# A change to a kernel

A Trainium2 kernel in Tile. Each change is traced through the code before it is run; then its result is given, and at the end why.

## The inputs

From the reference program:

~~~python
D_MODEL = 1024
BATCH = 1
SEQ = 2048
DEPTH = 1
DEC_BATCH = 8
DEC_SEQ = 16
PAST_LEN = 1024
CHUNK = 64
Q_BLOCK = 128
D_MIX = D_MODEL
SB_WIDTH = D_MIX // 2
SB_HEAD_DIM = 64
SB_HEADS = SB_WIDTH // SB_HEAD_DIM
HG_WIDTH = D_MIX - SB_WIDTH
HG_HEAD_DIM = 128
HG_HEADS = HG_WIDTH // HG_HEAD_DIM
SPLIT_WIDTHS = [SB_WIDTH] * 4 + [HG_WIDTH] * 4
D_IN = sum(SPLIT_WIDTHS)
DEEPNORM_ALPHA = (2 * DEPTH) ** 0.25
DEEPNORM_BETA = (8 * DEPTH) ** -0.25
LN_EPS = 1e-5
RMS_EPS = 1e-6
kernel_name = "stickbreak_hgrn2_deepnorm_stream_step"
_first_inputs = setup_inputs
_narrow_inputs = setup_inputs
~~~

The reference program's inputs, by name, type and shape:

~~~text
x_prompt: float32 [1, 2048, 1024]
x_sample: float32 [8, 16, 1024]
cache_k: float32 [1, 8, 8, 1024, 64]
cache_v: float32 [1, 8, 8, 1024, 64]
state_s: float32 [1, 8, 4, 128, 128]
w_in: float32 [1, 1024, 4096]
w_out: float32 [1, 1024, 1024]
lb_logits: float32 [2, 512]
hgrn_norm_g: float32 [1, 512]
ln_g: float32 [1, 1024]
ln_b: float32 [1, 1024]
~~~

## The kernel

This version passes the check below. Parts that the changes do not touch are left out, as marked.

~~~python
from contextlib import ExitStack
import numpy as np
import concourse.bass as bass
import concourse.tile as tile
from concourse import mybir
from concourse._compat import with_exitstack
F32 = mybir.dt.float32
F32R = mybir.dt.float32r
U8 = mybir.dt.uint8
AF = mybir.ActivationFunctionType
ALU = mybir.AluOpType
PSUM = bass.MemoryType.PSUM
DRAM = bass.MemoryType.DRAM
P = 128
DM = 1024
KT = DM // P
T = 2048
NB, TS = 8, 16
PAST = 1024
H, DH = 8, 64
HG, DG = 4, 128
ALPHA = 2.0 ** 0.25
LN_EPS = 1e-5
RMS_EPS = 1e-6
LEVELS = (1, 2, 4, 8, 16, 32, 64)
BLK = 16
TW = 384
TX = T + P
CW = 512
PASSES = ((0, 4), (4, 6), (6, 8))
HRATE = 1.0
SRATE = 0.95
CRATE = 2
ORATE = 0.9
QA, KA, VA, GA, QH, FH, IH, GH = (512 * i for i in range(8))
def constants():
    i = np.arange(P)
    s, t = i[:, None], i[None, :]
    x = s ^ t
    lev = np.stack([(s < t) & (x >= m) & (x < 2 * m) for m in LEVELS], 1)
    f = lambda a: np.ascontiguousarray(a, dtype=np.float32)
    c = {
        "ident": f(s == t),
        "ntri": f(np.where(t < s, 0.0, -2.0 ** 66)),
        "levels": f(lev),
        "tri16": f(np.arange(TS)[None, :] < (i % TS)[:, None]),
        "hmask": f((i // TS)[:, None] == np.arange(H)[None, :]),
    }
    return c
@with_exitstack
def stream_step_kernel(ctx: ExitStack, tc: tile.TileContext, x_prompt, x_sample, cache_k, cache_v, state_s,
# ... lines 52 to 56 left out
    mm, act, dve, pool, dma = nc.tensor.matmul, nc.scalar, nc.vector, nc.gpsimd, nc.sync
    ALLOC = lambda name, bufs=1, **k: tc.tile_pool(name=name, bufs=bufs, **({} if "space" in k and k["space"] == DRAM
                                                                             else {"reuse_waits": "tile"}), **k)
    f32 = lambda ap: ap.bitcast(F32)
    cst = ctx.enter_context(ALLOC("cst"))
    scr = ctx.enter_context(ALLOC("scr", space=DRAM))
    ident = cst.tile([P, P], F32, name="ident")
    dma.dma_start(ident, ident_d)
    identr = cst.tile([P, P], F32R, name="identr")
    ntri = cst.tile([P, P], F32R, name="ntri")
    lev = cst.tile([P, len(LEVELS), P], U8, name="lev")
    hmask = cst.tile([P, H], F32, name="hmask")
    qT_d = scr.tile([4, 2, P, TX], F32, name="qT_d")
    kT_d = scr.tile([4, 2, P, TX], F32, name="kT_d")
    gT_d = scr.tile([4, P, TX], F32, name="gT_d")
    vs_d = scr.tile([P, 512], F32, name="vs_d")
    v_d = scr.tile([TX, H, P], F32, name="v_d")
    mx_d = [scr.tile([P, TX], F32, name=f"mx_d{e}") for e in range(KT)]
    nhalf = cst.tile([P, 4], F32, name="nhalf")
    pool.memset(nhalf, -0.5)
    vecs = cst.tile([P, 12], F32, name="vecs")
    lb = cst.tile([P, HG], F32, name="lb")
    oml = cst.tile([P, HG], F32, name="oml")
    ng = vecs[:, 8:12]
    def copy(eng, dst, src):
        if eng is act:
            act.copy(dst, src)
        elif eng is pool:
            pool.tensor_scalar(dst, src, 1.0, None, ALU.mult)
        else:
            eng.tensor_copy(dst, src)
    def split(eng_hi, eng_lo, hi, lo, src):
        copy(eng_hi, hi, src)
        eng_lo.tensor_tensor(lo, src, f32(hi), ALU.subtract)
    late = []
    def defer(fn, n=2):
        late.append([n, fn])
    def tick():
        for d in late:
            d[0] -= 1
        while late and late[0][0] <= 0:
            late.pop(0)[1]()
    def rsqrt(dst, src, scale, eps):
        pool.tensor_scalar(dst, src, scale, eps, ALU.mult, ALU.add)
        pool.tensor_tensor(dst, dst, nhalf[:, :dst.shape[1]], ALU.pow)
    def bc(ap, n):
        return ap.unsqueeze(2).to_broadcast([ap.shape[0], ap.shape[1], n])
    LZ = 3
    LS = 2
    SB = 2 * LZ + 2
    PB = 4
    GO = 1
# ... lines 109 to 111 left out
    for job, (h, g0, g1) in enumerate(jobs):
# ... lines 113 to 118 left out
    NU = len(units)
    NS = 90
    HOLD = 1
    MG = 1
    SH0 = pool
    SH1 = dve
    KE = pool
    WE = dve
    SE = dve
    Ks, Vs, Qs, Gs, Os, U = {}, {}, {}, {}, {}, {}
    todo = {}
    later, later2, later3 = [], [], []
    def at(step, fn):
        todo.setdefault(max(step, -LZ - 9), []).append(fn)
    def load_k(job, i):
        h, g0, g1 = jobs[job]
        c = (g1 - 1) // 4 - i
        if c < 0:
            return
        if i == 0:
            Ks[job] = (wn if job == 0 else stk).tile([P, T], F32R, name="kst", tag="kst" if job else "wh")
        p, o = h // 2, (h % 2) * DH
        cs = slice(c * 1024, min((c + 1) * 1024, g1 * 256))
        for r in range(2):
            dma.dma_start(f32(Ks[job])[r * DH:(r + 1) * DH, cs], kT_d[p][r, o:o + DH, cs])
    def load_v(job, i):
        h, g0, g1 = jobs[job]
        c = (g1 - 1) // 4 - i
        if c < 0:
            return
        if i == 0:
            Vs[job] = stk.tile([P, 16, P], F32R, name="vst", tag="vst")
        b0, b1 = c * 8, min((c + 1) * 8, g1 * 2)
        dma.dma_start(f32(Vs[job])[:, b0:b1], v_d[b0 * P:b1 * P, h, :].rearrange("(b p) c -> p b c", p=P))
    def load_q(h, g):
        p, o = h // 2, (h % 2) * DH
        if h == g == 0:
            Qs["pre"] = wn.tile([P, 2, 2, 512], F32R, name="qr", tag="wl")
        q = Qs["pre"][:, g] if h == 0 and g < 2 else qk.tile([P, 2, 512], F32R, name="qr", tag="qr")
        cs = slice(g * 512, (g + 1) * 512)
        for r in range(2):
            dma.dma_start(f32(q)[r * DH:(r + 1) * DH], qT_d[p][:, o:o + DH, cs].rearrange("a d t -> d a t"))
        Qs[(h, g)] = q
    hg_ctx, wn_ctx = ExitStack(), ExitStack()
    wn = wn_ctx.enter_context(ALLOC("wn", side="right"))
    with ExitStack() as ph:
        E = lambda *a, **k: ph.enter_context(ALLOC(*a, **k))
        R = lambda *a, **k: hg_ctx.enter_context(ALLOC(*a, side="right", **k))
        hp = R("hp", 2)
        hw = R("hw", 2)
        stp = R("stp")
        xt = E("xt")
        wp = E("wp", 2)
        xr = E("xr", 2)
        ev = E("ev", 2)
        st = [[stp.tile([P, P], F32, name=f"st{h}_{j}") for j in range(3)] for h in range(HG)]
        pp = E("pp", 2, space=PSUM)
        pt = R("pt", 2, space=PSUM)
        psc = R("psc", 2, space=PSUM)
        pho = R("pho", 2, space=PSUM)
        x_s = x_sample.rearrange("b t d -> (b t) d")
        TILES = {0: [(0, 384), (384, 384), (768, 384)], 1: [(0, 384), (384, 384), (768, 256)]}
        def tok0(half, t):
            return T if half == 0 and t >= 1024 else half * 1024 + t
        def spans(half, t0, n):
            if half == 0 and t0 + n > 1024:
                return [(0, t0, 1024 - t0), (1024 - t0, T, t0 + n - 1024)]
            return [(0, half * 1024 + t0, n)]
        A = [(KA, 0), (QA, 0), (VA, 0), (GA, 0), (VA, 2), (KA, 1), (QA, 1), (GA, 1),
             (KA, 2), (QA, 2), (GA, 2), (KA, 3), (QA, 3), (GA, 3)]
        order = []
        for half in range(2):
# ... lines 191 to 197 left out
        wide = lambda sec: sec in (VA, IH)
        loads = []
        for i, (half, sec, j) in enumerate(order):
# ... lines 201 to 204 left out
        def load_raw(upto):
            while nload[0] < len(loads) and nload[0] < upto:
                i, c = loads[nload[0]]
                half, sec, j = order[i]
                c0 = sec + (j + c) * P
                r = wp.tile([P, KT, P], F32, name="wr", tag="wr")
                dma.dma_start(r, w_in[0][:, c0:c0 + P].rearrange("(k p) c -> p k c", p=P))
                raws[(i, c)] = r
                nload[0] += 1
# ... lines 214 to 217 left out
        def split_w(i):
            if i >= len(order):
                return
            w = wide(order[i][1])
            m = 2 if w else 1
            hi = (wn if w else wp).tile([P, KT, m * P], F32R, name="wh", tag="wh", bufs=1 if w else 2)
            lo = (wn if w else wp).tile([P, KT, m * P], F32R, name="wl", tag="wl", bufs=1 if w else 2)
            for c in range(m):
                load_raw(first_load[i] + c + 1)
                r = raws.pop((i, c))
                for k in range(0, KT, 4):
                    split(act, dve if i == 0 and k else pool, hi[:, k:k + 4, c * P:(c + 1) * P],
                          lo[:, k:k + 4, c * P:(c + 1) * P], r[:, k:k + 4])
            wts[i] = hi, lo
        xT = {}
        xraw = {}
        def load_x(half, b):
            if b >= (9 if half == 0 else 8) or (half, b) in xraw:
                return
            r = xr.tile([P, DM], F32, name=f"x{half}_{b}", tag="x")
            t = tok0(half, b * P)
            dma.dma_start(r, x_s if t == T else x_prompt[0, t:t + P, :])
            xraw[(half, b)] = r
        def prep_x(half, i):
            t0, n = TILES[half][i]
            xh = xt.tile([P, KT, TW], F32R, name="xh", tag=f"xh{i}")
            xl = xt.tile([P, KT, TW], F32R, name="xl", tag=f"xl{i}")
            xT[i] = xh, xl
            for b in range(t0 // P, (t0 + n) // P):
                load_x(half, b)
                load_x(half, b + 1)
                r = xraw[(half, b)]
                for k4 in range(2):
                    ps = pt.tile([P, 4, P], F32, name="xT", tag="pt")
                    for k in range(4):
                        c = (k4 * 4 + k) * P
                        nc.tensor.transpose(ps[:, k], r[:, c:c + P], ident)
                    o = b * P - t0
                    dst = lambda z: z[:, k4 * 4:k4 * 4 + 4, o:o + P]
                    split(act, dve, dst(xh), dst(xl), ps)
                    yield
        def pe_T(i, o, n, w):
            (wh, wl), (xh, xl) = w, xT[i]
            for k in range(KT):
                mm(o, wh[:, k], xh[:, k, :n], start=k == 0, stop=False)
                mm(o, wh[:, k], xl[:, k, :n], start=False, stop=False)
                mm(o, wl[:, k], xh[:, k, :n], start=False, stop=k == KT - 1)
                if k in (2, 5):
                    yield
        def pe_N(i, o, b, w):
            (wh, wl), (xh, xl) = w, xT[i]
            ts = slice(b * P, (b + 1) * P)
            for k in range(KT):
                mm(o, xh[:, k, ts], wh[:, k], start=k == 0, stop=False)
                mm(o, xh[:, k, ts], wl[:, k], start=False, stop=False)
                mm(o, xl[:, k, ts], wh[:, k], start=False, stop=k == KT - 1)
                if k == 3:
                    yield
        def silu_to(dst, o, n, scalar=None):
            sg = ev.tile([P, TW], F32, name="sg", tag="sg", bufs=1)
            act.activation(sg[:, :n], o, AF.Sigmoid)
            if scalar is None:
                dve.tensor_tensor(dst, o, sg[:, :n], ALU.mult)
            else:
                dve.scalar_tensor_tensor(dst, o, scalar, sg[:, :n], ALU.mult, ALU.mult)
        def evac_T(half, sec, j, i, o, n, hg):
# ... lines 284 to 290 left out
            elif sec == GH:
                silu_to(hg["g"][:, t0:t0 + n], o, n, ng[:, j:j + 1])
            else:
                e = ev.tile([P, TW], F32, name="ev", tag="ev")
                if sec == GA:
                    silu_to(e[:, :n], o, n)
                    out = [(gT_d[j], e)]
                else:
                    e2 = ev.tile([P, 2, TW], F32R, name="e2", tag="e2", bufs=3)
                    eh, el = e2[:, 0], e2[:, 1]
                    split(act, dve, eh[:, :n], el[:, :n], o)
                    d = (qT_d if sec == QA else kT_d)[j]
                    out = [(d[0], f32(eh)), (d[1], f32(el))]
                    if sec == KA:
                        act.copy(e[:, :n], o)
                for a, c, m in spans(half, t0, n):
                    for d, r in out:
                        defer(lambda d=d, r=r, a=a, c=c, m=m: dma.dma_start(d[:, c:c + m], r[:, a:a + m]))
                if sec == KA:
                    return (half, j, t0, n, e)
        def k_natural(half, j, t0, n, e):
            nb = n // P
            ps = pt.tile([P, 4, P], F32, name="kn", tag="pt")
            for b in range(nb):
                nc.tensor.transpose(ps[:, b], e[:, b * P:(b + 1) * P], ident)
            kn = ev.tile([P, 3, P], F32, name="kn", tag="kn")
            act.copy(kn[:, :nb], ps[:, :nb])
            defer(lambda: k_store(half, j, t0, n, kn))
        def k_store(half, j, t0, n, kn):
            for hh in range(2):
                src = kn[:, :, hh * DH:(hh + 1) * DH]
                for a, c, m in spans(half, t0, n):
                    b0, bn = a // P, m // P
                    if c == T:
                        for bb in range(NB):
                            dma.dma_start(k_sample[0, bb, 2 * j + hh], src[bb * TS:(bb + 1) * TS, b0])
                    else:
                        dma.dma_start(k_prompt[0, 0, 2 * j + hh, c:c + m].rearrange("(b p) d -> p b d", p=P),
                                      src[:, b0:b0 + bn])
        def evac_N(half, sec, j, i, b, o, hg):
            t = TILES[half][i][0] + b * P
            if sec == IH:
                for c in range(2):
                    dve.tensor_copy(hg[c][:, t // P], o[:, c * P:(c + 1) * P])
                return
            vt = ev.tile([P, 256], F32, name="vt", tag="kn")
            vs = ev.tile([P, 4, 2, DH], F32R, name="vs", tag="e2", bufs=3)
            o4 = o.rearrange("t (h d) -> t h d", d=DH)
            if tok0(half, t) < T:
                split(act, dve, vs[:, :, 0], vs[:, :, 1], o4)
            act.copy(vt, o)
            defer(lambda: v_store(j, tok0(half, t), vt, vs))
        def v_store(j, r0, vt, vs):
            if r0 < T:
                dma.dma_start(v_d[r0:r0 + P, 2 * j:2 * j + 4], f32(vs).rearrange("t h a d -> t h (a d)"))
            v3 = vt.rearrange("t (h d) -> t h d", d=DH)
            if r0 == T:
                dma.dma_start(vs_d[:, j * P:j * P + 256], vt)
            if r0 == T:
                for bb in range(NB):
                    dma.dma_start(v_sample[0, bb, 2 * j:2 * j + 4].rearrange("h t d -> t h d"),
                                  v3[bb * TS:(bb + 1) * TS])
            else:
                dma.dma_start(v_prompt[0, 0, 2 * j:2 * j + 4, r0:r0 + P].rearrange("h t d -> t h d"), v3)
        def hgrn(half, h, hg, t0, nch):
            n = nch * P
            smp = half == 0 and t0 + n > 1024
            npr = nch - 1 if smp else nch
            c0 = t0 // P
            q, f, g = (hg[a][:, t0:t0 + n] for a in "qfg")
            iv = lambda c: hg["i"][:, c0 + c]
            ch = lambda a, c: a[:, c * P:(c + 1) * P]
            if smp:
                s0 = xr.tile([P, NB, P], F32, name="s0", tag="x")
                dma.dma_start(s0, state_s[0, :, h].rearrange("b d e -> d b e"))
            kS = hw.tile([P, TW], F32, name="kS", tag="kS")[:, :n]
            dve.tensor_scalar(kS, f, -1.0, 1.0, ALU.mult, ALU.add)
            sc = hw.tile([P, 3, P], F32, name="sc", tag="sc")
            yield
            def scores(k):
                ps = psc.tile([P, 4, P], F32, name="ps", tag="ps")
                for c in range(k):
                    mm(ps[:, c], ch(kS, c), ch(q, c), start=True, stop=True)
                return ps[:, :k]
            ps = scores(nch)
            dve.tensor_tensor(sc[:, :nch], ps, ident.unsqueeze(1).to_broadcast([P, nch, P]), ALU.mult)
            dve.tensor_tensor(q, q, f, ALU.mult)
            yield
            tot = f
            tot16 = None
            for li, m in enumerate(LEVELS):
                k = nch if m < TS else npr
                if m < BLK:
                    ps = scores(k)
                    dve.copy_predicated(sc[:, :k], lev[:, li:li + 1].to_broadcast([P, k, P]), ps)
                else:
                    ps = psc.tile([P, 4, P], F32, name="ps", tag="ps")
# ... lines 388 to 399 left out
                nt = hw.tile([P, TW // 2 // m], F32, name=f"tot{m}", tag=f"tot{m}")[:, :nn // (2 * m)]
# ... lines 401 to 404 left out
                yield
            pk = pt.tile([P, 4, P], F32, name="pk", tag="pt")
            for c in range(nch):
                nc.tensor.transpose(pk[:, c], ch(kS, c), ident)
            kN = hw.tile([P, 3, P], F32, name="kN", tag="kN")
            act.copy(kN[:, :nch], pk[:, :nch])
            if smp:
                qz = xr.tile([P, NB, P], F32, name="qz", tag="x")
                pool.memset(qz, 0.0)
                for b in range(NB):
                    pool.tensor_copy(qz[:, b, b * TS:(b + 1) * TS], ch(q, npr)[:, b * TS:(b + 1) * TS])
            yield
            po = pho.tile([P, 4, P], F32, name="po", tag="po")
            pu = pt.tile([P, 4, P], F32, name="pu", tag="pt")
            for c in range(npr):
                mm(pu[:, c], kN[:, c], iv(c), start=True, stop=True)
            olds = []
            tmp = hw.tile([P, 2, P], F32, name="stt", tag="stt")
            cur = st[h][(c0 // 3 + 3 * half) % 3]
            for c in range(npr):
                olds.append(cur)
                new = tmp[:, c] if c < npr - 1 else st[h][(c0 // 3 + 3 * half + 1) % 3]
                if half == 0 and c0 + c == 0:
                    dve.tensor_copy(new, pu[:, c])
                else:
                    dve.scalar_tensor_tensor(new, cur, tot[:, c:c + 1], pu[:, c], ALU.mult, ALU.add)
                cur = new
            yield
            for c in range(npr):
                only = half == 0 and c0 + c == 0
                mm(po[:, c], sc[:, c], iv(c), start=True, stop=only)
# ... lines 436 to 442 left out
            ms = hw.tile([P, 4], F32, name="ms", tag="ms")
            sq = hw.tile([P, P], F32, name="sq", tag="sq", bufs=1)
# ... lines 445 to 447 left out
            rs = hw.tile([P, 4], F32, name="rs", tag="rs")
            rsqrt(rs[:, :nch], ms[:, :nch], 1.0 / DG, RMS_EPS)
            yield
            on = hw.tile([P, 3, P], F32, name="on", tag="on", bufs=1)
            dve.tensor_tensor(on[:, :nch], po[:, :nch], bc(rs[:, :nch], P), ALU.mult)
            yield
            pq = pt.tile([P, 4, P], F32, name="pq", tag="pt")
            for c in range(nch):
                nc.tensor.transpose(pq[:, c], on[:, c], ident)
            mo = hw.tile([P, 3, P], F32, name="mo", tag="mo")
            dve.tensor_tensor(mo[:, :nch], pq[:, :nch], g.rearrange("p (c t) -> p c t", t=P), ALU.mult)
            mf = mo.rearrange("p c t -> p (c t)")
            for a, c, m in spans(half, t0, n):
                defer(lambda a=a, c=c, m=m: dma.dma_start(mx_d[4 + h][:, c:c + m], mf[:, a:a + m]), 2)
            if half == 1 and t0 + n == 1024:
                dma.dma_start(s_prompt[0, 0, h], st[h][(c0 // 3 + 3 * half + 1) % 3])
            if smp:
                yield
                iz = qz
                pool.tensor_tensor(iz, iv(npr).unsqueeze(1).to_broadcast([P, NB, P]), bc(hmask, P), ALU.mult)
                yield
                for b in range(NB):
                    if b % 4 == 0:
                        pb = psc.tile([P, 4, P], F32, name="pb", tag="ps")
                        mm(pb, kN[:, npr], iz[:, b:b + 4], start=True, stop=True)
                    o = npr * P // TS + b
                    dve.scalar_tensor_tensor(s0[:, b], s0[:, b], tot16[:, o:o + 1], pb[:, b % 4], ALU.mult, ALU.add)
                defer(lambda: dma.dma_start(s_sample[0, :, h].rearrange("b d e -> d b e"), s0), 2)
        def small():
            levf = xr.tile([P, NB, P], F32, name="levf", tag="x")[:, :len(LEVELS)]
            dma.dma_start(levf, levels_d)
            dma.dma_start(hmask, hmask_d)
            vraw = cst.tile([12, P], F32, name="vraw")
            dma.dma_start(vraw[0:8, :], lb_logits.rearrange("r (h p) -> (r h) p", p=P))
            dma.dma_start(vraw[8:12, :], hgrn_norm_g[0].rearrange("(h p) -> h p", p=P))
            nt_raw = xr.tile([P, P], F32, name="nt_raw", tag="x")
            dma.dma_start(nt_raw, ntri_d)
            pool.tensor_copy(lev, levf)
            copy(pool, identr, ident)
            copy(pool, ntri, nt_raw)
            pv = pt.tile([P, 512], F32, name="pv", tag="pt")
            nc.tensor.transpose(pv[:, :12], vraw, ident[:12, :12])
            dve.tensor_copy(vecs, pv[:, :12])
            mx = cst.tile([P, HG], F32, name="lbmx")
            ee = cst.tile([P, 2, HG], F32, name="lbe")
            den = cst.tile([P, HG], F32, name="lbd")
            dve.tensor_tensor(mx, vecs[:, 0:4], vecs[:, 4:8], ALU.max)
            for r in range(2):
                dve.tensor_tensor(ee[:, r], vecs[:, 4 * r:4 * r + 4], mx, ALU.subtract)
            act.activation(ee, ee, AF.Exp)
            dve.tensor_tensor(den, ee[:, 0], ee[:, 1], ALU.add)
            dve.reciprocal(den, den)
            dve.tensor_tensor(lb, ee[:, 0], den, ALU.mult)
            dve.tensor_scalar(oml, lb, -1.0, 1.0, ALU.mult, ALU.add)
        chains = []
        credit = [0.0]
        def step_chain():
            if not chains:
                return False
            g = chains.pop(0)
            done = next(g[1], 0) == 0
            if not done:
                chains.insert(min(1, len(chains)), g)
            return True
        RATE = HRATE
        prep = []
        def run_prep(n):
            while prep and n:
                if next(prep[0], 0) == 0:
                    prep.pop(0)
                else:
                    n -= 1
        def weave(rate):
            tick()
            run_prep(1)
            credit[0] = min(credit[0] + rate, 2.0)
            while credit[0] >= 1.0 and step_chain():
                credit[0] -= 1.0
        def drain(upto):
            while any(c[0] <= upto for c in chains):
                step_chain()
                tick()
        def gen1(g):
            for _ in g:
                yield 1
# ... lines 533 to 536 left out
        prep.extend(gen1(prep_x(0, i)) for i in range(3))
        run_prep(2)
        split_w(0)
        hgs = {}
        ihs = {}
        for i, (half, sec, j) in enumerate(order):
            hg = None
            if sec == IH:
                drain(4 * half + j - 2)
                for c in range(2):
                    ihs[j + c] = hp.tile([P, 9, P], F32, name="hi", tag="hi", bufs=3)
                hg = [ihs[j], ihs[j + 1]]
            elif sec in (FH, QH, GH):
                if sec == FH:
                    drain(4 * half + j - 2)
                    hgs[j] = {a: hp.tile([P, 3 * TW], F32, name=f"h{a}", tag=f"h{a}") for a in "qfg"}
# ... lines 553 to 564 left out
            for ti, (t0, n) in enumerate(TILES[half]):
                if wide(sec):
                    for b in range(n // P):
                        ps = pp.tile([P, 512], F32, name="pj", tag="pj")
# ... lines 569 to 573 left out
                else:
                    ps = pp.tile([P, 512], F32, name="pj", tag="pj")
# ... lines 576 to 598 left out
        for _ in range(4):
            tick()
    with ExitStack() as ph:
        E = lambda *a, **k: ph.enter_context(ALLOC(*a, **k))
# ... lines 603 to 610 left out
        tri16 = fix.tile([P, TS], F32, name="tri16")
        dma.dma_start(tri16, tri16_d)
        NK = 4
        keeps = [fix.tile([P, CW + 1], F32, name=f"keep{i}") for i in range(NK)]
        for t in keeps:
            pool.memset(t[:, CW:CW + 1], 1.0)
        SC = DH ** -0.5
        cnt = [0]
        def new_keep(ks):
            cnt[0] += 1
            return ks[cnt[0] % len(ks)]
        def scan(kp, wd, carry, pr):
            kr = kp[:, CW - wd:CW + 1][:, ::-1]
            dve.tensor_tensor_scan(pr[:, CW - wd:CW + 1][:, ::-1], kr, kr, carry, ALU.mult, ALU.bypass)
        def load_g(h, g):
            gt = qk.tile([P, 512], F32, name="gt", tag="gt", bufs=3)
            for r in range(2):
                dma.dma_start(gt[r * DH:(r + 1) * DH],
                              gT_d[h // 2][(h % 2) * DH:(h % 2 + 1) * DH, g * 512:(g + 1) * 512])
            Gs[(h, g)] = gt
        for job, (h, g0, g1) in enumerate(jobs):
            n0 = first[job] - LZ
            for i in range(2):
                if job:
                    at(n0 - 5 + 2 * i, lambda j=job, i=i: load_k(j, i))
                at(n0 + i if job else -99, lambda j=job, i=i: load_v(j, i))
            for g in range(g0 // 2, g1 // 2):
                n1 = first[(h, g)] - LZ
                if job:
                    at(n1 - 4, lambda h=h, g=g: load_q(h, g))
                at(n1 + GO, lambda h=h, g=g: load_g(h, g))
        def width(u, j):
            job, G, lo, hi, top, bot = units[u]
            h = jobs[job][0]
            return min(hi, (2 * G + j + 1) * P) - lo
        def z_part(u, j):
            if u >= NU:
# ... lines 648 to 651 left out
            z = pz.tile([P, CW], F32, name="z", tag="pz")
# ... lines 653 to 658 left out
            s = row.tile([P, CW], F32, name="s", tag="s", bufs=SB)
# ... lines 660 to 666 left out
        def s_part(u, j):
            if u >= NU or u < 0:
                return
            job, G, lo, hi, top, bot = units[u]
            h = jobs[job][0]
            wd = width(u, j)
            s, kp = U[(u, j)]
            pr = row.tile([P, CW + 1], F32, name="pr", tag="pr", bufs=PB)
            scan(kp, wd, 1.0 if top else U[(u - 1, j)][1], pr)
            pool.tensor_tensor(s[:, :wd], s[:, :wd], pr[:, CW - wd + 1:CW + 1], ALU.mult)
            U[(u, j)] = [s, pr[:, CW - wd:CW - wd + 1]]
        pend_c = []
        hold = [0]
        def t_part(u, i):
# ... lines 681 to 688 left out
            pt_ = pw.tile([P, 512], F32, name="wt", tag="pw")
            th = wtp.tile([P, 512], F32R, name="wh", tag="wh")
            tl = wtp.tile([P, 512], F32R, name="wl", tag="wl")
# ... lines 692 to 698 left out
            def c_part():
                if diag:
                    Os[(h, G)] = pa.tile([P, 512], F32, name="po", tag="po")
                o = Os[(h, G)][:, :256]
                v = Vs[job]
                for ii in range(2):
                    q = slice(P if diag and ii == 1 else 0, 256)
                    x = slice(256 * ii, 256 * ii + q.stop - q.start)
                    mm(o[:, q], v[:, kb + ii], th[:, x], start=diag and ii == 0, stop=False)
                    mm(o[:, q], v[:, kb + ii], tl[:, x], start=False, stop=kb == 0 and ii == 1)
                if kb == 0:
                    return (h, G)
            pend_c.append(c_part)
        def flush_c():
            r = pend_c.pop(0)() if pend_c else None
            if r:
                finish(*r)
                hold[0] = HOLD
        def finish(h, G):
# ... lines 718 to 720 left out
            mg = qk.tile([P, 256], F32, name="mg", tag="mg")
            gate = lambda: dve.tensor_tensor(mg, po[:, :256], gt[:, g0:g0 + 256], ALU.mult)
            t1 = qk.tile([DH, 256], F32, name="t1", tag="t1")
            mo = qk.tile([DH, 256], F32, name="mo", tag="mo", bufs=3)
# ... lines 725 to 733 left out
            def store():
                dma.dma_start(mx_d[h // 2][r:r + DH, G * 256:(G + 1) * 256], mo)
                done.add((h, G))
            defer(store, 4 + MG)
        def sample_init():
            for r, (q, k) in enumerate(((qsh, ksh), (qsl, ksl))):
                dma.dma_start(f32(q), qT_d[:, r, :, T:].rearrange("a p t -> p a t"))
                dma.dma_start(f32(k), kT_d[:, r, :, T:].rearrange("a p t -> p a t"))
            dma.dma_start(vs, vs_d)
            dma.dma_start(gs, gT_d[:, :, T:].rearrange("a p t -> p a t"))
            for t in qbd:
                pool.memset(f32(t), 0.0)
            yield
        kraws, vraws = {}, {}
        def load_ks(b, c):
            if b >= NB:
                return
            t = skr.tile([P, 4, H, DH], F32, name="kr", tag="kr", bufs=2)
            dma.dma_start(t, cache_k[0, b, :, c * CW:(c + 1) * CW].rearrange("h (p j) d -> p j h d", j=4))
            kraws[(b, c)] = t
        def load_vs(b, c, jh):
            t = sk.tile([P, H, 2, DH], F32, name="vr", tag="vr", bufs=2)
            dma.dma_start(t, cache_v[0, b, :, c * CW:(c + 1) * CW].rearrange(
                "h (p j) d -> p h j d", j=4)[:, :, 2 * jh:2 * jh + 2])
            vraws[(b, c, jh)] = t
        rows = {}
        Q = lambda t, p: t[:, p * P:(p + 1) * P]
        def sample_k(b, c):
            qh_, ql_ = qbd
            cs = slice(b * TS, (b + 1) * TS)
            if c == 1:
# ... lines 765 to 769 left out
                sn = sk.tile([P, P], F32, name="sn", tag="sn")
# ... lines 771 to 773 left out
            def z_add(p, kh, kl):
                mm(zs, Q(qh_, p), kh, start=p == 0, stop=False)
                mm(zs, Q(qh_, p), kl, start=False, stop=False)
                mm(zs, Q(ql_, p), kh, start=False, stop=p == 3)
            ks_ = []
            for p in range(4):
                pk = px.tile([P, 4, P], F32, name="pk", tag="px")
                for j in range(4):
                    nc.tensor.transpose(pk[:, j], kr[:, j, 2 * p:2 * p + 2].rearrange("p h d -> p (h d)"), ident)
                kh = sk.tile([P, 4, P], F32R, name="kh", tag="kh", bufs=4)
                kl = sk.tile([P, 4, P], F32R, name="kl", tag="kl", bufs=4)
# ... lines 785 to 789 left out
            zs = px.tile([P, 4, P], F32, name="zs", tag="px")
# ... lines 791 to 794 left out
            s = sk.tile([P, CW], F32, name="ss", tag="ss", bufs=2)
# ... lines 796 to 799 left out
            if c == 1:
                zn = px.tile([P, 512], F32, name="zn", tag="px")[:, :TS]
# ... lines 802 to 809 left out
        def row_keep(s, wd, name):
            kp = skeeps[name]
            SE.tensor_scalar(kp[:, CW - wd:CW], s, -1.0, 1.0, ALU.mult, ALU.add)
            return kp
        def row_scan(kp, wd, carry):
            pr = sk.tile([P, CW + 1], F32, name="spr", tag="spr", bufs=2)
            scan(kp, wd, carry, pr)
            return pr
        def w_t(w, nj):
            pt_ = px.tile([P, 4, P], F32, name="swt", tag="px")
            for j in range(nj):
                nc.tensor.transpose(pt_[:, j], w[:, j], ident)
            wt_ = sk.tile([P, 4, P], F32, name="swT", tag="swT", bufs=2)
            copy(act, wt_[:, :nj], pt_[:, :nj])
            return wt_
        so = {}
        def sample_r(b, c):
# ... lines 827 to 833 left out
            if c == 1:
                pn = row_scan(kn, P, 1.0)
                rows["carry"] = pn[:, CW - P:CW - P + 1]
                wn = sk.tile([P, 1, P], F32, name="swn", tag="swn")
# ... lines 838 to 843 left out
            w = sk.tile([P, 4, P], F32, name="sw", tag="sw", bufs=2)
# ... lines 845 to 848 left out
        def sample_v(b, c):
# ... lines 850 to 855 left out
            if c == 1:
                so[b] = ps1.tile([P, 512], F32, name="so", tag="so")
# ... lines 858 to 867 left out
        def sample_o(b):
            om = sk.tile([P, 4, P], F32, name="om", tag="om")
# ... lines 870 to 872 left out
            pse = px.tile([P, 4, P], F32, name="pse", tag="px")
            for p in range(4):
                nc.tensor.transpose(pse[:, p], om[:, p], ident)
            def gate():
                for a in range(2):
                    for p in range(4):
                        r, q = slice(a * DH, (a + 1) * DH), (2 * p + a) * TS
                        dve.tensor_tensor(ms_[r, p, b * TS:(b + 1) * TS], pse[r, p, q:q + TS],
                                          gs[r, p, b * TS:(b + 1) * TS], ALU.mult)
            later.append(gate)
            yield
        def all_samples():
            yield from sample_init()
            load_vs(0, 1, 0)
            load_vs(0, 1, 1)
            yield
            seq = [(b, c) for b in range(NB) for c in (1, 0)]
            for n in range(len(seq) + 3):
                live = []
                if n >= 3 and seq[n - 3][1] == 0:
                    live.append(sample_o(seq[n - 3][0]))
                for lag, stage in ((2, sample_v), (1, sample_r), (0, sample_k)):
                    if 0 <= n - lag < len(seq):
                        live.append(stage(*seq[n - lag]))
                while live:
                    live = [g for g in live if next(g, 0) is None]
                    yield
            for p in range(4):
                dma.dma_start(mx_d[p][:, T:], ms_[:, p])
        done = set()
        credit = [0.0]
        def run_later():
            now = later[:]
            later[:], later2[:], later3[:] = later2[:], later3[:], []
            for fn in now:
                fn()
        def run_steps(n0, n1, guest, rate):
            for n in range(n0, n1):
                for fn in todo.pop(n, []):
                    fn()
                for i in range(2):
                    run_later()
                    s_part(n + LS, i)
                    if 0 <= n < NU:
                        t_part(n, i)
                    if n >= -LZ:
                        z_part(n + LZ, i)
                    if hold[0]:
                        hold[0] -= 1
                    elif pend_c:
                        while len(pend_c) > 2 or n >= NU and pend_c:
                            flush_c()
                            if hold[0]:
                                break
                    tick()
                    if n >= -LZ:
                        credit[0] += rate
                    while credit[0] >= 1:
                        next(guest, None)
                        credit[0] -= 1
        def last_chains():
            while step_chain():
                yield
# ... lines 936 to 939 left out
        for _ in range(4):
# ... lines 941 to 947 left out
        qsh = sk.tile([P, 4, P], F32R, name="qsh")
        qsl = sk.tile([P, 4, P], F32R, name="qsl")
        gs = sk.tile([P, 4, P], F32, name="gs")
        ksh = sk.tile([P, 4, P], F32R, name="ksh")
        ksl = sk.tile([P, 4, P], F32R, name="ksl")
        vs = sk.tile([P, 512], F32, name="vs")
        ms_ = sk.tile([P, 4, P], F32, name="ms_")
        skeeps = [sk.tile([P, CW + 1], F32, name="skp0"), sk.tile([P, CW + 1], F32, name="skp1")]
        for t in skeeps:
            pool.memset(t[:, CW:], 1.0)
        QW = 4 * 160 + 32
        qbd = [sk.tile([P, QW], F32R, name=f"qbd{i}") for i in range(2)]
        at(first[1], wn_ctx.close)
        guest = all_samples()
        credit[0] = 0.0
        run_steps(0, NS, guest, SRATE)
        for _ in guest:
            run_later()
# ... lines 966 to 970 left out
        woh = wo.tile([P, KT, DM], F32R, name="woh")
        wol = wo.tile([P, KT, DM], F32R, name="wol")
        lng = wo.tile([P, DM], F32, name="lng")
        lnb = wo.tile([P, DM], F32, name="lnb")
        xs_f = x_sample.rearrange("b t d -> (b t) d")
        ysf = y_sample.rearrange("b t d -> (b t) d")
        L = {}
        def load_wo():
            for e in range(KT):
                r = io.tile([P, DM], F32, name="wor", tag="xr", bufs=3)
                dma.dma_start(r, w_out[0, e * P:(e + 1) * P, :])
                yield
                split(act, dve if e % 2 else pool, woh[:, e], wol[:, e], r)
                yield
            dma.dma_start(lng, ln_g.to_broadcast([P, DM]))
            dma.dma_start(lnb, ln_b.to_broadcast([P, DM]))
        BLKS = [16] + list(range(16))
        def ready(k):
            return BLKS[k] == 16 or all((h, BLKS[k] // 2) in done for h in range(H))
        def out_load(k):
            if k >= len(BLKS) or k in L or not ready(k):
                return
            blk = BLKS[k]
            ms = []
            for hf in range(2):
                m = pools[0].tile([P, 4, P], F32, name="mt", tag=f"mt{hf}")
                for e in range(4):
                    dma.dma_start(m[:, e], mx_d[4 * hf + e][:, blk * P:(blk + 1) * P])
                ms.append(m)
            L[k] = {"m": ms}
        def out_x(k):
            if k not in L or "x" in L[k]:
                return
            blk = BLKS[k]
            x = pools[1].tile([P, DM], F32, name="xr", tag="xr", bufs=3)
            dma.dma_start(x, xs_f if blk == 16 else x_prompt[0, blk * P:(blk + 1) * P, :])
            L[k]["x"] = x
        def out_split(k, hf):
            if k not in L or hf in L[k]:
                return
            mh = pools[0].tile([P, 4, P], F32R, name="mh", tag=f"mh{hf}")
            ml = pools[0].tile([P, 4, P], F32R, name="ml", tag=f"ml{hf}")
            split(act, pool, mh, ml, L[k]["m"][hf])
            L[k][hf] = mh, ml
        def out_proj():
            yield from load_wo()
            for k, blk in enumerate(BLKS):
# ... lines 1018 to 1031 left out
                bs = io.tile([P, 2, 6], F32, name="bs", tag="bs")
                for c in range(2):
                    cs = slice(c * 512, (c + 1) * 512)
                    ps = px.tile([P, 512], F32, name="py", tag="px")
# ... lines 1036 to 1056 left out
        def run_tail():
            if tails:
                tails.pop(0)()
        def add_x(x, bs, c, cs, ps):
            dve.scalar_tensor_tensor(x[:, cs], x[:, cs], ALPHA, ps, ALU.mult, ALU.add)
            dve.bn_stats(bs[:, c], x[:, cs])
        def norm(blk, x, bs):
            mv = io.tile([P, 2], F32, name="mv", tag="mv")
            rd = io.tile([P, 1], F32, name="rd", tag="rd")
            def stats():
                dve.bn_aggr(mv, bs)
                rsqrt(rd, mv[:, 1:2], 1.0, LN_EPS)
            def center(cs, eng):
                if eng is dve:
                    dve.scalar_tensor_tensor(x[:, cs], x[:, cs], mv[:, 0:1], lng[:, cs], ALU.subtract, ALU.mult)
                else:
                    dve.tensor_scalar(x[:, cs], x[:, cs], mv[:, 0:1], rd, ALU.subtract, ALU.mult)
                    pool.tensor_tensor(x[:, cs], x[:, cs], lng[:, cs], ALU.mult)
            def shift(cs, eng):
                if eng is dve:
                    dve.scalar_tensor_tensor(x[:, cs], x[:, cs], rd, lnb[:, cs], ALU.mult, ALU.add)
                else:
                    pool.tensor_tensor(x[:, cs], x[:, cs], lnb[:, cs], ALU.add)
            def store(cs):
                dma.dma_start(ysf[:, cs] if blk == 16 else y_prompt[0, blk * P:(blk + 1) * P, cs], x[:, cs])
# ... lines 1082 to 1085 left out
            def both():
                shift(h0, SH0)
                shift(h1, SH1)
# ... lines 1089 to 1099 left out
        for _ in range(4):
            tick()
        for _ in guest:
            run_later()
_INS = ["x_prompt", "x_sample", "cache_k", "cache_v", "state_s", "w_in", "w_out", "lb_logits", "hgrn_norm_g",
        "ln_g", "ln_b"]
_OUTS = [(1, T, DM), (NB, TS, DM), (1, 1, H, T, DH), (1, 1, H, T, DH), (1, 1, HG, DG, DG),
         (1, NB, H, TS, DH), (1, NB, H, TS, DH), (1, NB, HG, DG, DG)]
def kernel(**inputs):
# ... lines 1109 to 1112 left out
    for name, a in [(n, np.ascontiguousarray(inputs[n])) for n in _INS] + list(constants().items()):
        arrays[f"in_{name}"] = a
        args.append(nc.dram_tensor(f"in_{name}", a.shape, mybir.dt.from_np(a.dtype), kind="ExternalInput").ap())
    for i, shape in enumerate(_OUTS):
        args.append(nc.dram_tensor(f"out_{i}", shape, F32, kind="ExternalOutput").ap())
# ... lines 1118 to 1122 left out
~~~

## The check

Each version is built for the chip and then run in the instruction-level simulator with its race detector on. The run must end, and the outputs must be finite and agree with the reference within bounds. A version can fail by a data race, a semaphore race, a deadlock, NaN or inf, wrong values, a read of memory that it has not written, or a refusal by the build. The simulator fills memory that was never written with NaN and refuses most reads of bytes that still belong to an earlier tile. Tile gives a tile its slot at its first write; tiles of one tag take their slots in the order in which the code first writes them, while other ready work may be reordered; a deadlock over slots is found when the kernel is built.

## Change 1, to the kernel above

~~~diff
--- before.py
+++ after.py
@@ -23,7 +23,10 @@
 LN_EPS = 1e-5
 RMS_EPS = 1e-6
 LEVELS = (1, 2, 4, 8, 16, 32, 64)
-BLK = 16
+BLK = 32
+EB = 2
+PRE = 2
+NL = LEVELS.index(BLK)
 TW = 384
 TX = T + P
 CW = 512
@@ -37,7 +40,7 @@
     i = np.arange(P)
     s, t = i[:, None], i[None, :]
     x = s ^ t
-    lev = np.stack([(s < t) & (x >= m) & (x < 2 * m) for m in LEVELS], 1)
+    lev = np.stack([(s < t) & (x >= m) & (x < 2 * m) for m in LEVELS[:NL]] + [s == t], 1)
     f = lambda a: np.ascontiguousarray(a, dtype=np.float32)
     c = {
         "ident": f(s == t),
@@ -64,11 +67,14 @@
     dma.dma_start(ident, ident_d)
     identr = cst.tile([P, P], F32R, name="identr")
     ntri = cst.tile([P, P], F32R, name="ntri")
-    lev = cst.tile([P, len(LEVELS), P], U8, name="lev")
+    ones = cst.tile([P, P], F32R, name="ones")
+    pool.memset(f32(ones), 1.0)
+    lev = cst.tile([P, NL + 1, P], U8, name="lev")
     hmask = cst.tile([P, H], F32, name="hmask")
     qT_d = scr.tile([4, 2, P, TX], F32, name="qT_d")
     kT_d = scr.tile([4, 2, P, TX], F32, name="kT_d")
     gT_d = scr.tile([4, P, TX], F32, name="gT_d")
+    ks_d = scr.tile([P, 512], F32, name="ks_d")
     vs_d = scr.tile([P, 512], F32, name="vs_d")
     v_d = scr.tile([TX, H, P], F32, name="v_d")
     mx_d = [scr.tile([P, TX], F32, name=f"mx_d{e}") for e in range(KT)]
@@ -171,7 +177,7 @@
         wp = E("wp", 2)
         xr = E("xr", 2)
         ev = E("ev", 2)
-        st = [[stp.tile([P, P], F32, name=f"st{h}_{j}") for j in range(3)] for h in range(HG)]
+        st = [[stp.tile([P, P], F32, name=f"st{h}_{j}") for j in range(2)] for h in range(HG)]
         pp = E("pp", 2, space=PSUM)
         pt = R("pt", 2, space=PSUM)
         psc = R("psc", 2, space=PSUM)
@@ -206,9 +212,13 @@
             while nload[0] < len(loads) and nload[0] < upto:
                 i, c = loads[nload[0]]
                 half, sec, j = order[i]
-                c0 = sec + (j + c) * P
-                r = wp.tile([P, KT, P], F32, name="wr", tag="wr")
-                dma.dma_start(r, w_in[0][:, c0:c0 + P].rearrange("(k p) c -> p k c", p=P))
+                c0 = sec + j * P
+                if wide(sec):
+                    r = wp.tile([P, 4, 2 * P], F32, name="wr", tag="wr")
+                    dma.dma_start(r, w_in[0][c * 512:(c + 1) * 512, c0:c0 + 2 * P].rearrange("(k p) c -> p k c", p=P))
+                else:
+                    r = wp.tile([P, KT, P], F32, name="wr", tag="wr")
+                    dma.dma_start(r, w_in[0][:, c0:c0 + P].rearrange("(k p) c -> p k c", p=P))
                 raws[(i, c)] = r
                 nload[0] += 1
         wts = {}
@@ -225,9 +235,10 @@
             for c in range(m):
                 load_raw(first_load[i] + c + 1)
                 r = raws.pop((i, c))
-                for k in range(0, KT, 4):
-                    split(act, dve if i == 0 and k else pool, hi[:, k:k + 4, c * P:(c + 1) * P],
-                          lo[:, k:k + 4, c * P:(c + 1) * P], r[:, k:k + 4])
+                n = 4 // m
+                for e in range(2):
+                    ks, kr = slice(4 * c + n * e, 4 * c + n * e + n), slice(n * e, n * e + n)
+                    split(act, dve if i == 0 and e else pool, hi[:, ks], lo[:, ks], r[:, kr])
             wts[i] = hi, lo
         xT = {}
         xraw = {}
@@ -296,7 +307,7 @@
                     silu_to(e[:, :n], o, n)
                     out = [(gT_d[j], e)]
                 else:
-                    e2 = ev.tile([P, 2, TW], F32R, name="e2", tag="e2", bufs=3)
+                    e2 = ev.tile([P, 2, TW], F32R, name="e2", tag="e2", bufs=EB)
                     eh, el = e2[:, 0], e2[:, 1]
                     split(act, dve, eh[:, :n], el[:, :n], o)
                     d = (qT_d if sec == QA else kT_d)[j]
@@ -317,16 +328,14 @@
             act.copy(kn[:, :nb], ps[:, :nb])
             defer(lambda: k_store(half, j, t0, n, kn))
         def k_store(half, j, t0, n, kn):
-            for hh in range(2):
-                src = kn[:, :, hh * DH:(hh + 1) * DH]
-                for a, c, m in spans(half, t0, n):
-                    b0, bn = a // P, m // P
-                    if c == T:
-                        for bb in range(NB):
-                            dma.dma_start(k_sample[0, bb, 2 * j + hh], src[bb * TS:(bb + 1) * TS, b0])
-                    else:
-                        dma.dma_start(k_prompt[0, 0, 2 * j + hh, c:c + m].rearrange("(b p) d -> p b d", p=P),
-                                      src[:, b0:b0 + bn])
+            for a, c, m in spans(half, t0, n):
+                b0, bn = a // P, m // P
+                if c == T:
+                    dma.dma_start(ks_d[:, j * P:(j + 1) * P], kn[:, b0])
+                    continue
+                for hh in range(2):
+                    dma.dma_start(k_prompt[0, 0, 2 * j + hh, c:c + m].rearrange("(b p) d -> p b d", p=P),
+                                  kn[:, b0:b0 + bn, hh * DH:(hh + 1) * DH])
         def evac_N(half, sec, j, i, b, o, hg):
             t = TILES[half][i][0] + b * P
             if sec == IH:
@@ -334,7 +343,7 @@
                     dve.tensor_copy(hg[c][:, t // P], o[:, c * P:(c + 1) * P])
                 return
             vt = ev.tile([P, 256], F32, name="vt", tag="kn")
-            vs = ev.tile([P, 4, 2, DH], F32R, name="vs", tag="e2", bufs=3)
+            vs = ev.tile([P, 4, 2, DH], F32R, name="vs", tag="e2", bufs=EB)
             o4 = o.rearrange("t (h d) -> t h d", d=DH)
             if tok0(half, t) < T:
                 split(act, dve, vs[:, :, 0], vs[:, :, 1], o4)
@@ -346,11 +355,7 @@
             v3 = vt.rearrange("t (h d) -> t h d", d=DH)
             if r0 == T:
                 dma.dma_start(vs_d[:, j * P:j * P + 256], vt)
-            if r0 == T:
-                for bb in range(NB):
-                    dma.dma_start(v_sample[0, bb, 2 * j:2 * j + 4].rearrange("h t d -> t h d"),
-                                  v3[bb * TS:(bb + 1) * TS])
-            else:
+            if r0 < T:
                 dma.dma_start(v_prompt[0, 0, 2 * j:2 * j + 4, r0:r0 + P].rearrange("h t d -> t h d"), v3)
         def hgrn(half, h, hg, t0, nch):
             n = nch * P
@@ -366,16 +371,18 @@
             kS = hw.tile([P, TW], F32, name="kS", tag="kS")[:, :n]
             dve.tensor_scalar(kS, f, -1.0, 1.0, ALU.mult, ALU.add)
             sc = hw.tile([P, 3, P], F32, name="sc", tag="sc")
+            dp = hw.tile([P, TW], F32, name="dp", tag="kN")[:, :n]
+            dh = hw.tile([P, TW], F32R, name="dh", tag="dh")[:, :n]
+            dl = hw.tile([P, TW], F32R, name="dl", tag="dl")[:, :n]
+            pool.memset(sc[:, :nch], 0.0)
+            dve.tensor_tensor(dp, q, kS, ALU.mult)
+            dve.tensor_tensor(q, q, f, ALU.mult)
             yield
             def scores(k):
                 ps = psc.tile([P, 4, P], F32, name="ps", tag="ps")
                 for c in range(k):
                     mm(ps[:, c], ch(kS, c), ch(q, c), start=True, stop=True)
                 return ps[:, :k]
-            ps = scores(nch)
-            dve.tensor_tensor(sc[:, :nch], ps, ident.unsqueeze(1).to_broadcast([P, nch, P]), ALU.mult)
-            dve.tensor_tensor(q, q, f, ALU.mult)
-            yield
             tot = f
             tot16 = None
             for li, m in enumerate(LEVELS):
@@ -402,7 +409,15 @@
                 tot = nt
                 if m == 8:
                     tot16 = nt
+                if m == 2:
+                    copy(act, dh, dp)
+                if m == 4:
+                    pool.tensor_tensor(dl, dp, f32(dh), ALU.subtract)
                 yield
+            ps = psc.tile([P, 4, P], F32, name="ps", tag="ps")[:, :nch]
+            mm(ps, ones, dh, start=True, stop=False)
+            mm(ps, ones, dl, start=False, stop=True)
+            dve.copy_predicated(sc[:, :nch], lev[:, NL:NL + 1].to_broadcast([P, nch, P]), ps)
             pk = pt.tile([P, 4, P], F32, name="pk", tag="pt")
             for c in range(nch):
                 nc.tensor.transpose(pk[:, c], ch(kS, c), ident)
@@ -420,10 +435,10 @@
                 mm(pu[:, c], kN[:, c], iv(c), start=True, stop=True)
             olds = []
             tmp = hw.tile([P, 2, P], F32, name="stt", tag="stt")
-            cur = st[h][(c0 // 3 + 3 * half) % 3]
+            cur = st[h][(c0 // 3 + half) % 2]
             for c in range(npr):
                 olds.append(cur)
-                new = tmp[:, c] if c < npr - 1 else st[h][(c0 // 3 + 3 * half + 1) % 3]
+                new = tmp[:, c] if c < npr - 1 else st[h][(c0 // 3 + half + 1) % 2]
                 if half == 0 and c0 + c == 0:
                     dve.tensor_copy(new, pu[:, c])
                 else:
@@ -460,7 +475,7 @@
             for a, c, m in spans(half, t0, n):
                 defer(lambda a=a, c=c, m=m: dma.dma_start(mx_d[4 + h][:, c:c + m], mf[:, a:a + m]), 2)
             if half == 1 and t0 + n == 1024:
-                dma.dma_start(s_prompt[0, 0, h], st[h][(c0 // 3 + 3 * half + 1) % 3])
+                dma.dma_start(s_prompt[0, 0, h], st[h][(c0 // 3 + half + 1) % 2])
             if smp:
                 yield
                 iz = qz
@@ -474,7 +489,7 @@
                     dve.scalar_tensor_tensor(s0[:, b], s0[:, b], tot16[:, o:o + 1], pb[:, b % 4], ALU.mult, ALU.add)
                 defer(lambda: dma.dma_start(s_sample[0, :, h].rearrange("b d e -> d b e"), s0), 2)
         def small():
-            levf = xr.tile([P, NB, P], F32, name="levf", tag="x")[:, :len(LEVELS)]
+            levf = xr.tile([P, NB, P], F32, name="levf", tag="x")[:, :NL + 1]
             dma.dma_start(levf, levels_d)
             dma.dma_start(hmask, hmask_d)
             vraw = cst.tile([12, P], F32, name="vraw")
@@ -537,6 +552,7 @@
         prep.extend(gen1(prep_x(0, i)) for i in range(3))
         run_prep(2)
         split_w(0)
+        run_prep(PRE)
         hgs = {}
         ihs = {}
         for i, (half, sec, j) in enumerate(order):
@@ -638,7 +654,7 @@
                 n1 = first[(h, g)] - LZ
                 if job:
                     at(n1 - 4, lambda h=h, g=g: load_q(h, g))
-                at(n1 + GO, lambda h=h, g=g: load_g(h, g))
+                at(n1 + GO if job else -99, lambda h=h, g=g: load_g(h, g))
         def width(u, j):
             job, G, lo, hi, top, bot = units[u]
             h = jobs[job][0]
@@ -958,6 +974,11 @@
         QW = 4 * 160 + 32
         qbd = [sk.tile([P, QW], F32R, name=f"qbd{i}") for i in range(2)]
         at(first[1], wn_ctx.close)
+        def new_rows(h):
+            for src, dst in ((ks_d, k_sample), (vs_d, v_sample)):
+                dma.dma_start(dst[0, :, h], src[:, h * DH:(h + 1) * DH].rearrange("(b t) d -> b t d", t=TS))
+        for h in range(H):
+            at(NS + 4 * h, lambda h=h: new_rows(h))
         guest = all_samples()
         credit[0] = 0.0
         run_steps(0, NS, guest, SRATE)
~~~

### Trace

1. Diff in order.
   - Constants: BLK 32, EB 2, PRE 2, NL; `levels` gets NL masks plus `s == t`.
   - `ones` (F32R) is added, `lev` is resized, and DRAM tile `ks_d` is added.
   - `st` goes from 3 tiles per head to 2.
   - `load_raw`/`split_w`: wide weights are loaded by halves of the contraction dimension.
   - Tag `e2` goes from 3 slots to 2.
   - `k_store`/`v_store`: sample rows go to `ks_d` and `vs_d`; the direct output stores go.
   - `hgrn`: the diagonal comes from `dp`, `dh`, `dl` and `ones`; `sc` is memset; the state index is mod 2.
   - `levf` is sliced to NL + 1; `run_prep(PRE)` is added.
   - Job 0's `load_g` moves to -99.
   - `new_rows` is scheduled at `NS + 4 * h`.

2. Masks. `LEVELS.index(32)` is 5, so levels 1, 2, 4, 8, 16 sit at 0..4 and the diagonal at 5. The stack is [128, 6, 128], as are the `levf` slice and `lev`. In the loop `m < BLK` reads `lev[:, li:li + 1]` for li 0..4. The m = 16 pass uses `k = npr`, so the sample chunk is skipped there; its sequences are 16 long and need only m = 1..8. The `else` body is partly left out, and whether it indexes `lev` is not shown. No printed line reads past index 5.

3. Diagonal. Is `dp` taken before `q` changes? `dve.tensor_tensor(dp, q, kS, ALU.mult)` precedes `q*f`, matching the old diagonal, whose scores preceded that multiplication. The copy at m = 2 writes `dh`, and m = 4 writes `dl = dp - dh`; both levels always run. The matmul against `ones` puts the column sum over d in every row, and the mask keeps s == t. The off-diagonal start is zero through `pool.memset(sc[:, :nch], 0.0)`, replacing the product with `ident`. `ones` is memset at the top through its F32 view, as `qbd` is.

4. Legality of the matmul. Output is [128, nch, 128], at most 384 fp32 = 1536 bytes, inside one 2 KiB bank, which the Trainium skill gives as the limit. The moving operand is the flat [128, n], with the same element count; whether the builder demands equal rank is not shown. The first matmul has `start=True`, the second False, and no other matmul targets that slot between them. `copy_predicated` has one PSUM input.

5. Tag `kN` now holds `dp` and then `kN` (1536 bytes each, 2 slots). Can it deadlock? `step_chain` pops index 0 and reinserts at 1, so two chains alternate. In each, `dp` is last read at m = 4, before `kN` is written. Offset by four steps, the write order is dpA, dpB, kNA, kNB: kNA needs dpA released, kNB needs dpB released, and both last reads precede in code. If A is past `kN` when B starts, dpB takes dpA's slot and kNB arrives about eight steps later, after A's end. Tags `dh` and `dl` have one live tile per chain. No cycle appears.

6. State tiles. Half 0, c0 = 0, 3, 6: cur 0, 1, 0, new 1, 0, 1. Half 1: cur (0+1)%2 = 1, 0, 1, new 0, 1, 0. The half-0 result is in 1 and half 1 starts from 1. The final store reads (2+1+1)%2 = 0, the tile last written.

7. Can the next tile's chain B overwrite chain A's `cur` before A uses `olds`? A writes st[1] in its state step and would read st[0] in the following `po` step (the reads are in left-out lines). B writes st[0] in its own state step. If A is at least one step ahead, alternation puts A's `po` step before B's state step, and Tile orders the accesses. If both start level, B's state write comes first and A would read a wrong state. The append of chains is left out. If it follows each tile's evacuation, `pe_T`'s two yields lie between appends, and with HRATE 1.0 A gains steps whenever the list is otherwise short. After A ends, B is far ahead of C. Printed lines do not show a level start, so this remains a risk rather than a finding.

8. Weights. Wide: r [128, 4, 256], rows c*512..c*512+511, columns sec + j*128 onward, 256 wide. With m = 2, n = 2: c = 0 fills k 0-1 and 2-3, c = 1 fills 4-5 and 6-7, each from r 0-1 and 2-3. Narrow: n = 4, k 0-3 and 4-7. All eight k planes are written, and `wr` keeps 4 KiB.

9. Tag `e2` with 2 slots. Is the first store issued before the third write? Deferred stores fall after two ticks. `pe_T` yields twice per tile, and `pe_N` once per block, giving two blocks before the third evacuation. `vt` and `e` (tags `kn`, `ev`) already live on two slots across the same deferred stores, with identical lifetimes. This closes if each yield ticks; the caller is left out, though `weave` begins with `tick()`.

10. Sample rows. `ks_d[:, j*P:(j+1)*P]` takes `kn[:, b0]`, the 128 rows being (b t), with head 2j+hh at column (2j+hh)*64. `vs_d` gets 256 columns at j*128 for j = 0, 2, covering heads 2j..2j+3 at h*64. `new_rows` reads `src[:, h*64:(h+1)*64]` as [8, 16, 64] into `dst[0, :, h]`, also [8, 16, 64]. All writes come in the first phase, flushed by ticks, and Tile tracks DRAM tiles.

11. Do steps 90..118 run? Each head has query groups needing 1, 1, 2, 2, 3, 3, 4, 4 units of 512 keys, 20 in all, so about 160 for eight heads. Steps after NS must reach NU, hence 118 is popped. The `run_steps` call for the steps after NS is in left-out lines.

12. `load_g` for job 0 at -99 is clamped to -12, where `load_v` also runs. It loads g = 0, 1 into two of three `gt` slots, in unchanged order; gT_d[0] columns 0..1023 were stored in half 0. `run_prep(PRE)` processes block 1 and loads block 2 into block 0's slot, already read.

13. Space: `dh`, `dl` and `ones` add 6656 bytes; `st`, `e2` and `lev` give back 2048 + 3072 + 128. The total cannot be formed.

14. Weighing. No printed line yields a fault. The riskiest new access is the state write into the older of two tiles; the step lead in `step_chain`'s alternation closes it provided chains are appended tile by tile. After that come the matmul's differing ranks and space. A pass is forecast; the likeliest failure otherwise is wrong values from the state.

Verdict before the run: it passes the check (chance of passing: 73 in 100).

### Result

The version passed the check.

## Why change 1 passed

A near version deadlocked:

~~~text
DeadlockException: Deadlock detected!
Tile dl_878 (needed by I-879, InstTensorTensor from kernel.py::373) is waiting for a slot of tag 'dl' (without tag= or offset=, a tile's tag is its name) of pool 'hw' (bufs=1); all of that tag's slots are held by dl_872.
Tile wr_985 (needed by I-986, InstDMACopy from kernel.py::213) is waiting for a slot of tag 'wr' (without tag= or offset=, a tile's tag is its name) of pool 'wp' (bufs=2); all of that tag's slots are held by wr_736, wr_828.
If the tiles on a line above must be live at the same time, raise bufs= for their tag or give some of them another tag.
  line 1127, in kernel: with tile.TileContext(nc) as tc:
~~~

From that version to this one (the hunks that bear on the fault; 17 others are left out):

~~~diff
--- before.py
+++ after.py
@@ -369,7 +372,10 @@
             dve.tensor_scalar(kS, f, -1.0, 1.0, ALU.mult, ALU.add)
             sc = hw.tile([P, 3, P], F32, name="sc", tag="sc")
-            dh = hw.tile([P, TW], F32R, name="dh", tag="dh", bufs=1)[:, :n]
-            dl = hw.tile([P, TW], F32R, name="dl", tag="dl", bufs=1)[:, :n]
-            pool.tensor_tensor(f32(dl), q, kS, ALU.mult)
+            dp = hw.tile([P, TW], F32, name="dp", tag="kN")[:, :n]
+            dh = hw.tile([P, TW], F32R, name="dh", tag="dh")[:, :n]
+            dl = hw.tile([P, TW], F32R, name="dl", tag="dl")[:, :n]
+            pool.memset(sc[:, :nch], 0.0)
+            dve.tensor_tensor(dp, q, kS, ALU.mult)
+            dve.tensor_tensor(q, q, f, ALU.mult)
             yield
             def scores(k):
@@ -378,12 +384,4 @@
                     mm(ps[:, c], ch(kS, c), ch(q, c), start=True, stop=True)
                 return ps[:, :k]
-            dve.tensor_tensor(q, q, f, ALU.mult)
-            copy(act, dh, f32(dl))
-            pool.tensor_tensor(dl, f32(dl), f32(dh), ALU.subtract)
-            yield
-            ps = psc.tile([P, 4, P], F32, name="ps", tag="ps")[:, :nch]
-            mm(ps, ones, dh, start=True, stop=False)
-            mm(ps, ones, dl, start=False, stop=True)
-            dve.tensor_tensor(sc[:, :nch], ps, ident.unsqueeze(1).to_broadcast([P, nch, P]), ALU.mult)
             tot = f
             tot16 = None
@@ -412,5 +410,13 @@
                 if m == 8:
                     tot16 = nt
+                if m == 2:
+                    copy(act, dh, dp)
+                if m == 4:
+                    pool.tensor_tensor(dl, dp, f32(dh), ALU.subtract)
                 yield
+            ps = psc.tile([P, 4, P], F32, name="ps", tag="ps")[:, :nch]
+            mm(ps, ones, dh, start=True, stop=False)
+            mm(ps, ones, dl, start=False, stop=True)
+            dve.copy_predicated(sc[:, :nch], lev[:, NL:NL + 1].to_broadcast([P, nch, P]), ps)
             pk = pt.tile([P, 4, P], F32, name="pk", tag="pt")
             for c in range(nch):
~~~

The tightest place is two interleaved `hgrn` chains sharing the diagonal's scratch tiles. `step_chain` pops the front and reinserts at `min(1, len(chains))`, so at most two chains are in progress.

The near version had `dh` and `dl` with `bufs=1`, and its first step ran `pool.tensor_tensor(f32(dl), q, kS, ALU.mult)`. The message has dl_878, needed by I-879, waiting while dl_872 holds the only slot. The two ids differ by six, which fits one chain's first step directly after another's. The second chain's write to `dl` therefore precedes, in code order, the first chain's subtract, which is also on Pool, and its matmul of `dl`. With Pool waiting at that write, the slot cannot be released: a cycle. The `wr` line likely follows, because `split` also uses Pool behind that blocked write.

Here `dh` and `dl` take the pool's two slots, one per chain. The product goes to `dp` in tag `kN`, also two slots. Its last read, `pool.tensor_tensor(dl, dp, f32(dh), ALU.subtract)` at m == 4, precedes the same chain's `kN` write, so two level chains get through. The slot rule comes from the message and from what "The check" says of Tile; the two-chain limit comes from code. Tile found the deadlock while building, so the near version was never run.

On a chip. No chip run of this version is shown, and a pass in the simulator leaves that open.

The trace in hindsight. Step 5 decided it: alternation of two chains, two slots, and `dp` read before `kN` is written.

Step 9 is false at "`vt` and `e` ... across the same deferred stores, with identical lifetimes": in the KA case `e` is read by `k_natural` and never stored, and only GA stores it; `vt` does share `v_store` with `vs`.

Step 7 left a level start open. The near version's ids suggest one occurred there, though not whether both chains had the same head. The pass settles that no overwrite of `st` beyond the bounds occurred in this run; the append stays unseen. The pass also settles operand rank and space. Steps 7, 9 and 11 leaned on left-out lines.

To carry over. When scratch inside interleaved generators is added, count how many generators can be between its first write and last read, and compare with `bufs`; check too whether the releasing instruction sits behind the blocked write on the same engine.
